# A change to a kernel

A Trainium2 kernel in Tile. Each change is traced through the code before it is run; then its result is given, and at the end why.

## The inputs

From the reference program:

~~~python
D_MODEL = 1024
BATCH = 1
SEQ = 256
DEPTH = 2
HEAD_DIM = 64
ROPE_DIM = HEAD_DIM // 4
ROPE_THETA = 500000.0
NORM_EPS = 1e-6
ATTN_SCALE = HEAD_DIM ** -0.5
Q_BLOCK = 32
NSA_HEADS = 8
NSA_KV_GROUPS = 2
NSA_GROUP_SIZE = NSA_HEADS // NSA_KV_GROUPS
CMP_BLOCK = 32
CMP_STRIDE = 16
CMP_HIDDEN = 2 * HEAD_DIM
SLC_BLOCK = 64
N_SLC = 16
N_LOCAL_BLOCKS = 2
SEL_FORCE_SCORE = 1e4
WINDOW = 512
DSA_HEADS = 8
IDX_HEADS = 8
IDX_DIM = 64
IDX_WEIGHT_SCALE = (IDX_HEADS * IDX_DIM) ** -0.5
DSA_TOPK_MAX = 256
D_FF = -(-8 * D_MODEL // (3 * 256)) * 256
NSA_WIDTH = NSA_HEADS * HEAD_DIM
DSA_WIDTH = DSA_HEADS * HEAD_DIM
KV_WIDTH = NSA_KV_GROUPS * HEAD_DIM
IN_SIZES = (
    NSA_WIDTH,
    KV_WIDTH, KV_WIDTH,
    KV_WIDTH, KV_WIDTH,
    KV_WIDTH, KV_WIDTH,
    3 * NSA_HEADS,
    DSA_WIDTH, DSA_WIDTH, DSA_WIDTH,
    IDX_HEADS * IDX_DIM, IDX_DIM, IDX_HEADS,
    D_MODEL, D_MODEL,
)
D_IN = sum(IN_SIZES)
kernel_name = 'nsa_dsa_gated_hybrid_block'
def setup_inputs(seed: int = 0) -> dict:
    key = jax.random.key(seed)
    ks = jax.random.split(key, 21)
    def nrm(k, shape, scale):
        return jax.random.normal(k, shape, jnp.float32) * scale
    flat = CMP_BLOCK * HEAD_DIM
    return {
        'x': nrm(ks[0], (BATCH, SEQ, D_MODEL), 1.0),
        'attn_norm': 1.0 + nrm(ks[1], (DEPTH, D_MODEL), 0.01),
        'w_in': nrm(ks[2], (DEPTH, D_MODEL, D_IN), D_MODEL ** -0.5),
        'cmpk_pos': nrm(ks[3], (DEPTH, CMP_BLOCK, HEAD_DIM), 0.1),
        'cmpk_w1': nrm(ks[4], (DEPTH, flat, CMP_HIDDEN), flat ** -0.5),
        'cmpk_b1': nrm(ks[5], (DEPTH, CMP_HIDDEN), 0.01),
        'cmpk_w2': nrm(ks[6], (DEPTH, CMP_HIDDEN, HEAD_DIM), CMP_HIDDEN ** -0.5),
        'cmpk_b2': nrm(ks[7], (DEPTH, HEAD_DIM), 0.01),
        'cmpv_pos': nrm(ks[8], (DEPTH, CMP_BLOCK, HEAD_DIM), 0.1),
        'cmpv_w1': nrm(ks[9], (DEPTH, flat, CMP_HIDDEN), flat ** -0.5),
        'cmpv_b1': nrm(ks[10], (DEPTH, CMP_HIDDEN), 0.01),
        'cmpv_w2': nrm(ks[11], (DEPTH, CMP_HIDDEN, HEAD_DIM), CMP_HIDDEN ** -0.5),
        'cmpv_b2': nrm(ks[12], (DEPTH, HEAD_DIM), 0.01),
        'w_branch_nsa': nrm(ks[13], (DEPTH, NSA_WIDTH, D_MODEL), NSA_WIDTH ** -0.5),
        'w_branch_dsa': nrm(ks[14], (DEPTH, DSA_WIDTH, D_MODEL), DSA_WIDTH ** -0.5),
        'w_out': nrm(ks[15], (DEPTH, D_MODEL, D_MODEL), D_MODEL ** -0.5),
        'ffn_norm': 1.0 + nrm(ks[16], (DEPTH, D_MODEL), 0.01),
        'w_ffn_gate': nrm(ks[17], (DEPTH, D_MODEL, D_FF), D_MODEL ** -0.5),
        'w_ffn_up': nrm(ks[18], (DEPTH, D_MODEL, D_FF), D_MODEL ** -0.5),
        'w_ffn_down': nrm(ks[19], (DEPTH, D_FF, D_MODEL), D_FF ** -0.5),
        'final_norm': 1.0 + nrm(ks[20], (D_MODEL,), 0.01),
    }
def setup_inputs(seed=0):
    import zlib
    import numpy as np
    out = dict(_drawn_inputs(seed))
    spreads = {}
    factors = {'attn_norm': 3.226,
     'cmpk_pos': 7.985,
     'cmpk_b1': 8.0,
     'cmpk_b2': 8.0,
     'cmpv_b1': 8.0,
     'cmpv_b2': 8.0,
     'ffn_norm': 4.281,
     'final_norm': 5.883}
    for name, (base, spread) in spreads.items():
        noise = np.random.default_rng([zlib.crc32(name.encode()), seed]).standard_normal(out[name].shape)
        drawn = base * np.exp(spread * noise) if base else spread * noise
        out[name] = jnp.asarray(drawn.astype(out[name].dtype))
    for name, factor in factors.items():
        out[name] = (out[name] * factor).astype(out[name].dtype)
    return out
~~~

## The kernel

This version passes the check below.

~~~python
from contextlib import ExitStack
import numpy as np
import concourse.bass as bass
import concourse.tile as tile
from concourse import mybir
from concourse._compat import with_exitstack
F32 = mybir.dt.float32
F32R = mybir.dt.float32r
AF = mybir.ActivationFunctionType
ALU = mybir.AluOpType
AX = mybir.AxisListType
PSUM = bass.MemoryType.PSUM
P = 128
SEQ = 256
NT = SEQ // P
D = 1024
KD = D // P
DEPTH = 2
D_IN = 5472
D_FF = 2816
KF = D_FF // P
EPS = 1e-6
NEG = -1e30
TAKEN = -3e38
TOPK = 64
WARM = 11
HALF = (slice(0, 64), slice(64, 128))
PTB = 8
C_KCMP, C_VCMP, C_KSLC, C_VSLC, C_KWIN, C_VWIN, C_NG = 512, 640, 768, 896, 1024, 1152, 1280
C_DQ, C_DK, C_DV, C_IQ, C_IK, C_IW, C_GN, C_GD = 1304, 1816, 2328, 2840, 3352, 3416, 3424, 4448
K_ID, K_ZERO, K_CAUS, K_CB, K_C01, K_ROPE, K_BD = 0, 128, 256, 384, 416, 448, 512
K_SUM = 520
K_N = 584
R_AN, R_FN, R_KB1, R_VB1, R_KB2, R_KP, R_VP = 0, 16, 32, 34, 36, 38, 70
COLS = 102
def _columns(v):
    rows = [v["attn_norm"].reshape(-1, P), v["ffn_norm"].reshape(-1, P), v["cmpk_b1"], v["cmpv_b1"],
            np.concatenate([v["cmpk_b2"], v["cmpk_b2"]], axis=1),
            v["cmpk_pos"].reshape(-1, P), v["cmpv_pos"].reshape(-1, P)]
    return np.ascontiguousarray(np.concatenate(rows, axis=0).T)
def _constants():
    c = np.zeros((P, K_N), np.float32)
    p = np.arange(P)
    c[p, K_ID + p] = 1.0
    c[:, K_CAUS:K_CAUS + P] = np.where(p[None, :] <= p[:, None], 0.0, NEG)
    inv = np.float32(500000.0) ** (-np.arange(0, 16, 2, dtype=np.float32) / np.float32(16))
    blk = np.arange(16)
    for i in range(NT):
        t = i * P + p
        ok = (blk[None, :] * 16 + 31 <= t[:, None]) & (blk[None, :] < 15)
        c[:, K_CB + 16 * i:K_CB + 16 * i + 16] = np.where(ok, 0.0, NEG)
        c[:, K_C01 + 16 * i:K_C01 + 16 * i + 16] = ok
        ang = t.astype(np.float32)[:, None] * inv[None, :]
        cs, sn = np.cos(ang), np.sin(ang)
        c[:, K_ROPE + 32 * i:K_ROPE + 32 * i + 32] = np.concatenate([cs, cs, -sn, sn], axis=1)
    r, g = p // 32, (p // 16) % 2
    c[p, K_BD + r * 2 + g] = 1.0
    c[p, K_SUM + p % 64] = 1.0
    return c
@with_exitstack
def hybrid_trunk(ctx: ExitStack, tc: tile.TileContext, a: dict, out: bass.AP):
    nc = tc.nc
    const = ctx.enter_context(tc.tile_pool(name="const", bufs=1))
    wraw = ctx.enter_context(tc.tile_pool(name="wraw", bufs=5))
    wspl = ctx.enter_context(tc.tile_pool(name="wspl", bufs=4))
    acts = ctx.enter_context(tc.tile_pool(name="acts", bufs=2))
    one = ctx.enter_context(tc.tile_pool(name="one", bufs=1))
    work = ctx.enter_context(tc.tile_pool(name="work", bufs=2))
    small = ctx.enter_context(tc.tile_pool(name="small", bufs=3))
    ps = ctx.enter_context(tc.tile_pool(name="ps", bufs=2, space=PSUM))
    def bank(tag, bufs):
        return ps.tile([P, 512], F32, tag=tag, name=tag, bufs=bufs)
    def mm_bank():
        return bank("mm", 3)
    def yv_bank():
        return bank("yv", 1)
    def tr_bank():
        return bank("tr", 2)
    def sc_bank():
        return bank("sc", 2)
    zeros = work.tile([P, 512], mybir.dt.bfloat16, tag="k2", name="zeros", bufs=3)
    nc.vector.memset(zeros, 0.0)
    idle = bank("tr", 2)
    for k in range(WARM):
        nc.tensor.matmul(idle, zeros[:, 0:P], zeros, start=True, stop=True)
    cols = const.tile([P, COLS], F32, name="cols")
    nc.sync.dma_start(cols, a["cols"])
    warm = const.tile([P, 1], F32, name="warm")
    nc.vector.memset(warm, 0.0)
    nc.scalar.activation(warm, warm, AF.Exp)
    mhalf = const.tile([P, 1], F32, name="mhalf")
    nc.vector.memset(mhalf, -0.5)
    x = [one.tile([P, D], F32, tag=f"x{i}", name=f"x{i}") for i in range(NT)]
    cst = const.tile([P, K_N], F32, name="cst")
    vb2 = const.tile([P, DEPTH, 64], F32, name="vb2")
    w2 = const.tile([P, DEPTH, 2, 64], F32, name="w2")
    ident = cst[:, K_ID:K_ID + P]
    sum2 = cst[:, K_SUM:K_SUM + 64]
    def after(tile_corner, made):
        nc.vector.tensor_copy(tile_corner, made)
    def load_x(kg, made):
        if kg == 0:
            return
        dst, src = [(x[0], a["x"][0, 0:P, :]), (x[1], a["x"][0, P:2 * P, :]), (cst, a["cst"])][kg - 1]
        after(dst[:, 0:1], made)
        nc.sync.dma_start(dst, src)
    def load_rest(made):
        after(vb2[:, 0, 0:1], made)
        for kind in range(2):
            after(w2[:, 0, kind, 0:1], made)
        nc.gpsimd.dma_start(vb2, a["cmpv_b2"].rearrange("(o l) d -> o l d", o=1).broadcast_to((P, DEPTH, 64)))
        for kind, nm in ((0, "cmpk_w2"), (1, "cmpv_w2")):
            nc.gpsimd.dma_start(w2[:, :, kind], a[nm].rearrange("l p d -> p l d"))
    kcbd = const.tile([P, 2, 16], F32, name="kcbd")
    nc.vector.memset(kcbd, 0.0)
    hid = const.tile([P, 2, 2, 16], F32, name="hid")
    nc.vector.memset(hid, 0.0)
    def weights(src, kt, n, pair=None):
        raw = wraw.tile([P, 1024], F32, tag="raw", name="raw")
        rv = raw[:, 0:kt * n].rearrange("p (k n) -> p k n", k=kt)
        if callable(src):
            src(rv)
        else:
            nc.sync.dma_start(rv, src.rearrange("(k p) n -> p k n", p=P))
        hi, lo = pair or [wspl.tile([P, 1024], F32R, tag=t, name=t) for t in ("hi", "lo")]
        nc.scalar.activation(hi[:, 0:kt * n], raw[:, 0:kt * n], AF.Copy)
        nc.vector.tensor_sub(lo[:, 0:kt * n], raw[:, 0:kt * n], hi[:, 0:kt * n].bitcast(F32))
        return (hi[:, 0:kt * n].rearrange("p (k n) -> p k n", k=kt),
                lo[:, 0:kt * n].rearrange("p (k n) -> p k n", k=kt))
    def mul3(dst, act, k, i, w, wk, n0, n, first, last):
        xh, xl = (t[:, k, i * P:(i + 1) * P] for t in act)
        wh, wl = (t[:, wk, n0:n0 + n] for t in w)
        nc.tensor.matmul(dst, xh, wh, start=first, stop=False)
        nc.tensor.matmul(dst, xh, wl, start=False, stop=False)
        nc.tensor.matmul(dst, xl, wh, start=False, stop=last)
    def project(act, src, c0, n, before=None, late=None, banks=(mm_bank, mm_bank), loaded=None):
        dst = [b() for b in banks]
        ws = []
        def step(i, kg):
            for k in range(2):
                kk = kg * 2 + k
                mul3(dst[i][:, 0:n], act, kk, i, ws[kg], k, 0, n, kk == 0, kk == KD - 1)
        lag = 0 if late is None else 2
        for kg in range(KD // 2 + lag):
            if kg < KD // 2:
                if before is not None:
                    before(kg)
                ws.append(weights(src[kg * 256:(kg + 1) * 256, c0:c0 + n], 2, n))
                if loaded is not None:
                    loaded(kg, ws[kg][1][:, 0, 0:1].bitcast(F32))
                step(0, kg)
            if late is not None and kg == 0:
                late()
            if kg >= lag:
                step(1, kg - lag)
        return dst
    def split_act(kt):
        hi = acts.tile([P, kt, SEQ], F32R, tag="ah", name="ah")
        lo = acts.tile([P, kt, SEQ], F32R, tag="al", name="al")
        return hi, lo
    def scale_split(dh, dl, src, g):
        nc.scalar.activation(dh, src, AF.Copy, scale=g)
        nc.vector.scalar_tensor_tensor(dl, src, g, dh.bitcast(F32), ALU.mult, ALU.subtract)
    class Norm:
        def __init__(self, gcol):
            self.act, self.gcol = split_act(KD), gcol
            self.ss = [small.tile([P, 2], F32, tag="ss", name="ss") for _ in range(NT)]
            self.rstd = [None] * NT
        def g(self, kk):
            return cols[:, self.gcol + kk:self.gcol + kk + 1]
        def square(self, i, j):
            junk = work.tile([P, 512], mybir.dt.bfloat16, tag="k2", name="junk", bufs=3)
            nc.scalar.activation(junk, x[i][:, j * 512:(j + 1) * 512], AF.Square, accum_out=self.ss[i][:, j:j + 1])
            if j == 1:
                self.rstd[i] = rms(self.ss[i])
        def turn(self, i, j):
            tok = slice(i * P, (i + 1) * P)
            tp = tr_bank()
            for k in range(4):
                nc.tensor.transpose(tp[:, k * P:(k + 1) * P], x[i][:, (j * 4 + k) * P:(j * 4 + k + 1) * P], ident)
            ks = [j * 4 + k for k in range(4)]
            for k, kk in enumerate(ks):
                nc.scalar.activation(self.act[0][:, kk, tok], tp[:, k * P:(k + 1) * P], AF.Copy, scale=self.g(kk))
            for k, kk in enumerate(ks):
                nc.vector.scalar_tensor_tensor(self.act[1][:, kk, tok], tp[:, k * P:(k + 1) * P], self.g(kk),
                                               self.act[0][:, kk, tok].bitcast(F32), ALU.mult, ALU.subtract)
    def rms(ss):
        ms = small.tile([P, 1], F32, tag="ms", name="ms")
        nc.vector.tensor_scalar(ms, ss[:, 0:1], ss[:, 1:2], 1.0 / D, ALU.add, ALU.mult)
        nc.vector.tensor_scalar(ms, ms, EPS, None, ALU.add)
        r = small.tile([P, 1], F32, tag="rstd", name="rstd", bufs=4)
        nc.gpsimd.tensor_tensor(r, ms, mhalf, ALU.pow)
        return r
    def rope(v, i, hshape):
        nh = int(np.prod(hshape))
        cc = cst[:, K_ROPE + 32 * i:K_ROPE + 32 * i + 16]
        sn = cst[:, K_ROPE + 32 * i + 16:K_ROPE + 32 * i + 32]
        t1 = work.tile([P, 9, 16], F32, tag="rope1", name="rope1", bufs=1)
        t2 = work.tile([P, 9, 16], F32, tag="rope2", name="rope2")
        if len(hshape) == 1:
            t1, t2 = t1[:, 0:nh], t2[:, 0:nh]
            def bc(ap):
                return ap.unsqueeze(1).broadcast_to((P, nh, ap.shape[-1]))
            cut = lambda t, lo, hi: t[:, :, lo:hi]
        else:
            t1, t2 = (t[:, 0:nh].rearrange("p (a b) c -> p a b c", a=hshape[0]) for t in (t1, t2))
            def bc(ap):
                return ap.unsqueeze(1).unsqueeze(1).broadcast_to((P, *hshape, ap.shape[-1]))
            cut = lambda t, lo, hi: t[:, :, :, lo:hi]
        nc.vector.tensor_mul(t1, cut(v, 0, 16), bc(cc))
        nc.vector.tensor_mul(cut(t2, 0, 8), cut(v, 8, 16), bc(sn[:, 0:8]))
        nc.vector.tensor_mul(cut(t2, 8, 16), cut(v, 0, 8), bc(sn[:, 8:16]))
        nc.vector.tensor_add(cut(v, 0, 16), t1, t2)
    def transpose_into(dst, parts):
        tp = tr_bank()
        for k, piece in enumerate(parts):
            nc.tensor.transpose(tp[:, k * P:(k + 1) * P], piece, ident)
        nc.any.tensor_copy(dst, tp[:, 0:len(parts) * P].rearrange("p (k t) -> p k t", t=P))
    def evac(dst, src, r):
        nc.scalar.activation(dst, src, AF.Copy, scale=r)
    def softmax(segs, bias, gate):
        n, nb = len(segs), len(segs) and 4 // len(segs)
        pr = work.tile([P, n, nb * P], F32, tag="pr", name="pr", bufs=8)
        mx = small.tile([P, n], F32, tag="mx", name="mx")
        sm = small.tile([P, n], F32, tag="sm", name="sm")
        c = small.tile([P, n], F32, tag="c", name="c")
        b3 = bias.rearrange("p (b t) -> p b t", t=P)
        for h, v in enumerate(segs):
            nc.vector.tensor_tensor_reduce(pr[:, h].rearrange("p (b t) -> p b t", t=P), v, b3,
                                           -0.125, 3.4e38, ALU.add, ALU.min, accum_out=mx[:, h:h + 1])
        for h in range(n):
            nc.scalar.activation(pr[:, h], pr[:, h], AF.Exp, bias=mx[:, h:h + 1], scale=-1.0,
                                 accum_out=sm[:, h:h + 1])
        if gate is None:
            nc.vector.tensor_scalar_max(sm, sm, 1e-30)
        else:
            nc.vector.scalar_tensor_tensor(sm.rearrange("p (a b) -> p a b", b=2), sm.rearrange("p (a b) -> p a b", b=2),
                                           1e-30, gate, ALU.max, ALU.mult)
        nc.vector.reciprocal(c, sm)
        for h in range(n):
            nc.vector.tensor_scalar_mul(pr[:, h], pr[:, h], c[:, h:h + 1])
        pt = work.tile([P, 4, P], F32, tag="pt", name="pt", bufs=PTB)
        transpose_into(pt, [pr[:, h, b * P:(b + 1) * P] for h in range(n) for b in range(nb)])
        return pt
    def stack(dst, src):
        for e in range(2):
            nc.scalar.activation(dst[e][HALF[e]], src[HALF[e]], AF.Copy)
        for e in range(2):
            nc.vector.tensor_sub(dst[e][HALF[1 - e]], src[HALF[e]], dst[e][HALF[e]].bitcast(F32))
    def twice(dh, dl, src):
        for e in range(2):
            nc.scalar.activation(dh[e][HALF[e]], src[HALF[e]], AF.Copy)
            nc.any.tensor_copy(dh[e][HALF[1 - e]], src[HALF[e]])
        for e in range(2):
            for h in (e, 1 - e):
                nc.vector.tensor_sub(dl[e][HALF[h]], src[HALF[e]], dh[e][HALF[e]].bitcast(F32))
    def score(o, q, k):
        pairs = [(q, t) for t in k] if isinstance(k, (list, tuple)) else [(t, k) for t in q]
        for n, (u, v) in enumerate(pairs):
            nc.tensor.matmul(o, u, v, start=n == 0, stop=n == 1)
    ALL = cst[:, K_ZERO:K_ZERO + 2 * P]
    def causal(i):
        return ALL[:, P:2 * P] if i == 0 else ALL
    nm_in = Norm(R_AN)
    xT = acts.tile([P, KD, SEQ], F32, tag="al", name="xT")
    def first(kg):
        ks = slice(kg * 2, kg * 2 + 2)
        nc.sync.dma_start(xT[:, ks], a["xT"][kg * 256:(kg + 1) * 256].rearrange("(k p) t -> p k t", p=P))
        for kk in range(kg * 2, kg * 2 + 2):
            scale_split(nm_in.act[0][:, kk], nm_in.act[1][:, kk], xT[:, kk], nm_in.g(kk))
    for l in range(DEPTH):
        w_in = a["w_in"][l]
        act = nm_in.act
        ga = one.tile([P, KF * SEQ], F32, tag="bigA", name="ga")
        gb = one.tile([P, KF * SEQ], F32, tag="bigB", name="gb")
        def carve(t, o, *shape):
            n = int(np.prod(shape))
            v = t[:, o:o + n]
            return v.rearrange("p (a b) -> p a b", a=shape[0]) if len(shape) == 2 else v
        pj = carve(ga, 0, NT, 792)
        dv = carve(ga, 1584, NT, 512)
        qT, dqT = carve(ga, 2608, 4, SEQ), carve(ga, 3632, 4, SEQ)
        accs = carve(ga, 4656, NT, SEQ)
        ks = one.tile([P, 4, NT, 2 * P], F32R, tag="ks", name="ks")
        kh, kl = [ks[:, g] for g in range(2)], [ks[:, 2 + g] for g in range(2)]
        qs = one.tile([P, 2, 4, SEQ], F32R, tag="qs", name="qs")
        ikT = carve(ga, 5168, P)
        gates = carve(gb, 0, NT, 2 * D)
        w1s = [gb[:, z * 1024:(z + 1) * 1024].rearrange("p (m h) -> p m h", h=P) for z in range(4)]
        pji = carve(gb, 4096, NT, 648)
        dkT = carve(gb, 4096, 4, SEQ)
        vbd = carve(gb, 5120, 8, 64)
        H = (C_GN - C_IQ) // 2
        if l > 0:
            with tc.manual_schedule(engines={nc.tensor.engine}):
                ds = [project(act, w_in, C_IQ, H, late=lambda: nm_in.turn(1, 1))]
            ds.append(project(act, w_in, C_IQ + H, H))
        else:
            ds = [project(act, w_in, C_IQ, H, first, banks=(sc_bank, sc_bank)),
                  project(act, w_in, C_IQ + H, H, banks=(mm_bank, yv_bank), loaded=load_x)]
            for i in range(NT):
                for h in range(2):
                    nm_in.square(i, h)
        rstd = nm_in.rstd
        for j, d in enumerate(ds):
            for i in range(NT):
                evac(pji[:, i, j * H:(j + 1) * H], d[i][:, 0:H], rstd[i])
        if l == 0:
            load_rest(pji[:, 0, 0:1])
        iw = small.tile([P, NT, 8], F32, tag="iw", name="iw", bufs=1)
        dbias = []
        iqs = one.tile([P, 2, 4, SEQ], F32R, tag="qs", name="iqs")[:, :, :, 0:P]
        iks = one.tile([P, 4, NT, 2 * P], F32R, tag="ks", name="iks").rearrange("p a b t -> p a (b t)")[:, 0:2, 0:SEQ]
        for i in range(NT):
            nc.vector.tensor_scalar_mul(iw[:, i], pji[:, i, 576:584], 512 ** -0.5)
            rope(pji[:, i, 0:576].rearrange("p (h d) -> p h d", d=64), i, (9,))
            nc.vector.tensor_copy(pji[:, i, 576:640], pji[:, i, 512:576])
            tok = slice(i * P, (i + 1) * P)
            qp = tr_bank()
            for k in range(4):
                nc.tensor.transpose(qp[:, k * P:(k + 1) * P], pji[:, i, k * P:(k + 1) * P], ident)
            q3 = qp.rearrange("p (k t) -> p k t", t=P)
            if i == 0:
                iqT = work.tile([P, 4, P], F32, tag="pr", name="iqT", bufs=8)
                nc.scalar.activation(iqT, q3, AF.Copy)
            else:
                stack([iqs[:, e] for e in range(2)], q3)
            kp = tr_bank()[:, 0:P]
            nc.tensor.transpose(kp, pji[:, i, 512:640], ident)
            nc.scalar.activation(iks[:, 0, tok], kp, AF.Copy)
            if i == 0:
                nc.scalar.activation(ikT, kp, AF.Copy)
            nc.vector.tensor_sub(iks[:, 1, tok], kp, iks[:, 0, tok].bitcast(F32))
        for i in range(NT):
            nk = P * (i + 1)
            acc = accs[:, i, 0:nk]
            prev = causal(i)
            per = 512 // nk
            for p0 in range(0, 4, per):
                sbs = [sc_bank() for _ in range(2)]
                for p in range(p0, p0 + per):
                    outs = [sb[:, (p - p0) * nk:(p - p0 + 1) * nk] for sb in sbs]
                    if i == 0:
                        for e in range(2):
                            nc.tensor.matmul(outs[e], iqT[HALF[e], p], ikT[HALF[e]], start=True, stop=True)
                    else:
                        for e in range(2):
                            score(outs[e], iqs[:, e, p], [iks[:, z] for z in range(2)])
                for e in range(2):
                    rl = work.tile([P, 512], F32, tag="k2", name="rl", bufs=3)
                    nc.scalar.activation(rl, sbs[e], AF.Relu)
                    for p in range(p0, p0 + per):
                        h = 2 * p + e
                        nc.vector.scalar_tensor_tensor(acc, rl[:, (p - p0) * nk:(p - p0 + 1) * nk],
                                                       iw[:, i, h:h + 1], prev, ALU.mult, ALU.add)
                        prev = acc
            dbias.append(acc)
        for r in range(TOPK // 8):
            for acc in dbias:
                m8 = small.tile([P, 8], F32, tag="m8", name="m8")
                nc.vector.max(m8, acc)
                nc.vector.match_replace(acc, m8, acc, TAKEN)
        for i, acc in enumerate(dbias):
            nc.vector.tensor_scalar(acc, acc, TAKEN, NEG, ALU.not_equal, ALU.mult)
            nc.vector.tensor_add(acc, acc, causal(i))
        C0 = C_KCMP
        nq = [None, None]
        for c0, n in ((512, 512), (1024, 280), (0, 512)):
            d = project(act, w_in, c0, n)
            for i in range(NT):
                if c0 == 0:
                    nq[i] = work.tile([P, 512], F32, tag="q2", name="nq", bufs=3)
                    evac(nq[i].rearrange("p (r g d) -> p r g d", r=4, g=2),
                         d[i].rearrange("p (g r d) -> p r g d", g=2, r=4), rstd[i])
                else:
                    evac(pj[:, i, c0 - C0:c0 - C0 + n], d[i][:, 0:n], rstd[i])
        eg = small.tile([P, NT, 24], F32, tag="eg", name="eg", bufs=1)
        kvP = work.tile([P, 2, 2, P], F32, tag="k2", name="kvP", bufs=3)
        for i in range(NT):
            rope(pj[:, i, 0:768].rearrange("p (a b d) -> p a b d", a=3, b=4)[:, :, 0:2], i, (3, 2))
            rope(nq[i].rearrange("p (h d) -> p h d", d=64), i, (8,))
            sp = tr_bank()
            for kind, c0 in ((0, C_KCMP), (1, C_VCMP)):
                nc.tensor.transpose(sp[:, kind * P:(kind + 1) * P], pj[:, i, c0 - C0:c0 - C0 + P], ident)
            s4 = sp[:, 0:256].rearrange("p (k c t) -> p k c t", k=2, t=2)
            for g in range(2):
                for par in range(2):
                    nc.any.tensor_copy(kvP[HALF[par], :, g, i * 64:(i + 1) * 64], s4[HALF[g], :, :, par])
            kp = tr_bank()
            for k, c in enumerate((C_KSLC, C_KWIN)):
                nc.tensor.transpose(kp[:, k * P:(k + 1) * P], pj[:, i, c - C0:c - C0 + P], ident)
            twice([t[:, i] for t in kh], [t[:, i] for t in kl], kp[:, 0:2 * P])
            tok = slice(i * P, (i + 1) * P)
            qp = tr_bank()
            for r in range(4):
                nc.tensor.transpose(qp[:, r * P:(r + 1) * P], nq[i][:, r * P:(r + 1) * P], ident)
            q3 = qp.rearrange("p (r t) -> p r t", t=P)
            nc.scalar.activation(qT[:, :, tok], q3, AF.Copy)
            stack([qs[:, g, :, tok] for g in range(2)], q3)
            nc.scalar.activation(eg[:, i], pj[:, i, C_NG - C0:C_NG - C0 + 24], AF.Exp, scale=-1.0)
            nc.vector.tensor_scalar(eg[:, i], eg[:, i], 1.0, None, ALU.add)
        hp = sc_bank()
        blks = []
        for kind in range(2):
            blk = work.tile([P, 16, 32], F32, tag="pr", name="blk", bufs=8)
            blk4 = blk.rearrange("p m (g c) -> p m g c", g=2)
            nc.vector.memset(blk4[:, :, :, 15:16].rearrange("p m g c -> p (m g) c"), 0.0)
            pos = (R_KP, R_VP)[kind] + 16 * l
            for half in range(2):
                src = kvP[:, kind].rearrange("p g (c m) -> p m g c", m=8)[:, :, :, half:half + 15]
                po = cols[:, pos + half * 8:pos + half * 8 + 8].unsqueeze(2).broadcast_to((P, 8, 15))
                for g in range(2):
                    nc.vector.tensor_add(blk4[:, half * 8:(half + 1) * 8, g, 0:15], src[:, :, g], po)
            blks.append(blk)
        strips = [(half, kind) for half in range(2) for kind in range(2)]
        for (half, kind), w1 in zip(strips, w1s):
            if l == 0:
                after(w1[:, 0, 0:1], pji[:, 0, 0:1])
            src = a[("cmpk_w1", "cmpv_w1")[kind]][l, half * 1024:(half + 1) * 1024]
            nc.sync.dma_start(w1, src.rearrange("(m p) h -> p m h", p=P))
        with tc.manual_schedule(engines={nc.tensor.engine}):
            for m in range(8):
                for (half, kind), w1 in zip(strips, w1s):
                    q = 32 * (2 * half + kind)
                    nc.tensor.matmul(hp[q:q + 32, 0:P], blks[kind][:, half * 8 + m], w1[:, m],
                                     start=m == 0, stop=m == 7, tile_position=(0, q))
        hs = work.tile([P, P], F32, tag="hs", name="hs", bufs=1)
        nc.vector.tensor_copy(hs, hp[:, 0:P])
        hT = sc_bank()
        nc.tensor.matmul(hT[:, 0:64], hs, sum2, start=True, stop=True)
        u = small.tile([P, 2, 2, 16], F32, tag="gu", name="gu", bufs=1)
        t = small.tile([P, 2, 2, 16], F32, tag="gt", name="gt", bufs=1)
        for kind in range(2):
            b1 = (R_KB1, R_VB1)[kind] + l
            nc.vector.tensor_scalar(u[:, kind].rearrange("p g c -> p (g c)"), hT[:, kind * 32:(kind + 1) * 32],
                                    cols[:, b1:b1 + 1], None, ALU.add)
        us, ts, hs = (z.rearrange("p k g c -> p (k g c)") for z in (u, t, hid))
        nc.vector.tensor_mul(ts, us, us)
        nc.vector.tensor_scalar(ts, ts, 0.044715, 1.0, ALU.mult, ALU.add)
        nc.vector.tensor_mul(ts, ts, us)
        nc.scalar.activation(ts, ts, AF.Tanh, scale=float(np.sqrt(2.0 / np.pi)))
        nc.vector.scalar_tensor_tensor(hs, ts, 1.0, us, ALU.add, ALU.mult)
        kp = sc_bank()
        for g in range(2):
            nc.tensor.matmul(kp[g * 64:(g + 1) * 64, 0:16], w2[:, l, 0], hid[:, 0, g], start=True, stop=True)
        for g in range(2):
            s = slice(g * 64, (g + 1) * 64)
            nc.scalar.activation(kcbd[s, g], kp[s, 0:16], AF.Identity, scale=0.5, bias=cols[s, R_KB2 + l:R_KB2 + l + 1])
        hrep = small.tile([P, 4, 32], F32, tag="hrep", name="hrep", bufs=1)
        nc.vector.tensor_copy(hrep, hid[:, 1].rearrange("p g c -> p (g c)").unsqueeze(1).broadcast_to((P, 4, 32)))
        vp = sc_bank()
        nc.tensor.matmul(vp[:, 0:64], hrep.rearrange("p r c -> p (r c)"), w2[:, l, 1], start=True, stop=True)
        vc = small.tile([P, 64], F32, tag="vc", name="vc", bufs=1)
        nc.vector.scalar_tensor_tensor(vc, vp[:, 0:64], 0.5, vb2[:, l], ALU.mult, ALU.add)
        nc.vector.tensor_mul(vbd, vc.unsqueeze(1).broadcast_to((P, 8, 64)),
                             cst[:, K_BD:K_BD + 8].unsqueeze(2).broadcast_to((P, 8, 64)))
        for c0, dst in ((C_DQ, dqT), (C_DK, dkT), (C_DV, None)):
            d = project(act, w_in, c0, 512)
            for i in range(NT):
                if dst is None:
                    evac(dv[:, i], d[i], rstd[i])
                    continue
                q = work.tile([P, 512], F32, tag="q2", name="dq", bufs=3)
                evac(q, d[i], rstd[i])
                rope(q.rearrange("p (h d) -> p h d", d=64), i, (8,))
                transpose_into(dst[:, :, i * P:(i + 1) * P], [q[:, k * P:(k + 1) * P] for k in range(4)])
        ya = split_act(KD)
        def y_out(bank, k0, tok):
            y3 = bank.rearrange("p (k t) -> p k t", t=P)
            nc.any.tensor_copy(ya[0][:, k0:k0 + 4, tok], y3)
            nc.vector.tensor_sub(ya[1][:, k0:k0 + 4, tok], y3, ya[0][:, k0:k0 + 4, tok].bitcast(F32))
        def nsa(i):
            tok = slice(i * P, (i + 1) * P)
            nk = P * (i + 1)
            cb = sc_bank()
            for r in range(4):
                nc.tensor.matmul(cb[:, r * 32:(r + 1) * 32], qT[:, r, tok], kcbd.rearrange("p g c -> p (g c)"),
                                 start=True, stop=True)
            pc = work.tile([P, 8, 16], F32, tag="pc", name="pc")
            m8 = small.tile([P, 8], F32, tag="cm", name="cm")
            s8 = small.tile([P, 8], F32, tag="cs", name="cs")
            bias = cst[:, K_CB + 16 * i:K_CB + 16 * i + 16].unsqueeze(1).broadcast_to((P, 8, 16))
            ok = cst[:, K_C01 + 16 * i:K_C01 + 16 * i + 16].unsqueeze(1).broadcast_to((P, 8, 16))
            nc.vector.tensor_add(pc, cb[:, 0:128].rearrange("p (h c) -> p h c", h=8), bias)
            nc.vector.tensor_reduce(m8, pc, AX.X, ALU.max)
            nc.vector.tensor_sub(pc, pc, m8.unsqueeze(2).broadcast_to((P, 8, 16)))
            nc.scalar.activation(pc, pc, AF.Exp, scale=0.125)
            nc.vector.tensor_mul(pc, pc, ok)
            nc.vector.tensor_reduce(s8, pc, AX.X, ALU.add)
            nc.vector.tensor_scalar_max(s8, s8, 1e-30)
            nc.vector.scalar_tensor_tensor(s8.rearrange("p (r g) -> p r g", g=2),
                                           eg[:, i, 0:8].rearrange("p (g r) -> p r g", g=2), 1.0,
                                           s8.rearrange("p (r g) -> p r g", g=2), ALU.mult, ALU.mult)
            nc.vector.reciprocal(m8, s8)
            nc.vector.tensor_mul(pc, pc, m8.unsqueeze(2).broadcast_to((P, 8, 16)))
            pct = work.tile([P, 1, P], F32, tag="pct", name="pct")
            transpose_into(pct, [pc.rearrange("p h c -> p (h c)")])
            per = 2 - i
            yn = yv_bank()
            done = []
            for r0 in range(0, 4, per):
                pts = []
                sbs = [sc_bank() for _ in range(2)]
                outs = [[sb[:, n * 256 * (i + 1):(n + 1) * 256 * (i + 1)] for n in range(per)] for sb in sbs]
                for r in range(r0, r0 + per):
                    for g in range(2):
                        score(outs[g][r - r0], qs[:, g, r, tok],
                              [t[g][:, 0:i + 1].rearrange("p b t -> p (b t)") for t in (kh, kl)])
                for g in range(2):
                    segs = []
                    for o in outs[g]:
                        ov = o.rearrange("p (b k t) -> p k b t", b=i + 1, k=2)
                        segs += [ov[:, 0], ov[:, 1]]
                    gate = eg[:, i, 8:24].rearrange("p (k g r) -> p g r k", k=2, g=2)[:, g, r0:r0 + per]
                    pts.append(softmax(segs, causal(i), gate))
                done.append((r0, pts))
            with tc.manual_schedule(engines={nc.tensor.engine}):
                for n, (r, kind, b, g) in enumerate((r, kind, b, g) for r in range(3, -1, -1) for kind in range(2)
                                                    for b in range(i + 1) for g in (1, 0)):
                    r0, pts = done[r // per]
                    vcol = (C_VSLC, C_VWIN)[kind] - C0 + g * 64
                    nc.tensor.matmul(yn[g * 64:(g + 1) * 64, r * P:(r + 1) * P], pj[:, b, vcol:vcol + 64],
                                     pts[g][:, ((r - r0) * 2 + kind) * (i + 1) + b], start=n < 2, stop=False)
            for r in range(4):
                nc.tensor.matmul(yn[:, r * P:(r + 1) * P], vbd[:, 2 * r:2 * r + 2].rearrange("p g d -> p (g d)"),
                                 pct[:, 0], start=False, stop=r == 3)
            y_out(yn, 0, tok)
        def dsa(i):
            tok = slice(i * P, (i + 1) * P)
            nk = P * (i + 1)
            per = 512 // nk
            yd = yv_bank()
            done = []
            for p0 in range(0, 4, per):
                pts = []
                sbs = [sc_bank() for _ in range(2)]
                for p in range(p0, p0 + per):
                    outs = [sb[:, (p - p0) * nk:(p - p0 + 1) * nk] for sb in sbs]
                    if i == 0:
                        for e in range(2):
                            nc.tensor.matmul(outs[e], dqT[HALF[e], p, 0:P], dkT[HALF[e], p, 0:P], start=True, stop=True)
                    else:
                        for e in range(2):
                            score(outs[e], [dqs[:, z, p] for z in (e, 2 + e)], dks[:, e, p])
                for sb in sbs:
                    segs = sb.rearrange("p (h b t) -> p h b t", h=per, t=P)
                    pts.append(softmax([segs[:, h] for h in range(per)], dbias[i], None))
                done.append((p0, pts))
            with tc.manual_schedule(engines={nc.tensor.engine}):
                for p in range(3, -1, -1):
                    p0, pts = done[p // per]
                    for b in range(i + 1):
                        for e in (1, 0):
                            v0 = (2 * p + e) * 64
                            nc.tensor.matmul(yd[e * 64:(e + 1) * 64, p * P:(p + 1) * P], dv[:, b, v0:v0 + 64],
                                             pts[e][:, (p - p0) * (i + 1) + b], start=p == 3 and b == 0,
                                             stop=p == 0 and b == i)
            y_out(yd, 4, tok)
        for i in range(NT):
            nsa(i)
        dks = one.tile([P, 2, 4, SEQ], F32R, tag="qs", name="dks")
        dqs = one.tile([P, 4, NT, 2 * P], F32R, tag="ks", name="dqs").rearrange("p z b (c t) -> p z (b c) t", t=P)
        stack([dks[:, e] for e in range(2)], dkT)
        twice([dqs[:, e] for e in range(2)], [dqs[:, 2 + e] for e in range(2)], dqT[:, :, P:])
        dsa(0)
        dsa(1)
        rhalf = []
        for i in range(NT):
            rh = small.tile([P, 1], F32, tag="rhalf", name="rhalf")
            nc.vector.tensor_scalar_mul(rh, rstd[i], 0.5)
            rhalf.append(rh)
        for j in range(4):
            d = project(act, w_in, C_GN + j * 512, 512)
            for i in range(NT):
                nc.scalar.activation(gates[:, i, j * 512:(j + 1) * 512], d[i], AF.Tanh, scale=rhalf[i])
        mg = {}
        ma = split_act(KD)
        def nsa_rows(kg, j):
            def load(dst):
                for g in range(2):
                    r0 = g * 256 + kg * 128
                    nc.sync.dma_start(dst[g * 64:(g + 1) * 64],
                                      a["w_branch_nsa"][l, r0:r0 + 128, j * 512:(j + 1) * 512]
                                      .rearrange("(r d) n -> d r n", d=64))
            return load
        def branch(br, j, i, w):
            d = mm_bank()
            for k in range(4):
                mul3(d, ya, br * 4 + k, i, w[k // 2], k % 2, 0, 512, k == 0, k == 3)
            gv = gates[:, i, br * D + j * 512:br * D + (j + 1) * 512]
            if br == 0:
                mg[i, j] = work.tile([P, 512], F32, tag="pr", name="mg", bufs=8)
                nc.vector.scalar_tensor_tensor(mg[i, j], gv, 1.0, d, ALU.add, ALU.mult)
                return
            nc.vector.scalar_tensor_tensor(gv, gv, 1.0, d, ALU.add, ALU.mult)
            nc.vector.tensor_add(mg[i, j], mg[i, j], gv)
            tp = tr_bank()
            for k in range(4):
                nc.tensor.transpose(tp[:, k * P:(k + 1) * P], mg[i, j][:, k * P:(k + 1) * P], ident)
            t3 = tp.rearrange("p (k t) -> p k t", t=P)
            dh = ma[0][:, j * 4:(j + 1) * 4, i * P:(i + 1) * P]
            nc.scalar.activation(dh, t3, AF.Copy)
            nc.vector.tensor_sub(ma[1][:, j * 4:(j + 1) * 4, i * P:(i + 1) * P], t3, dh.bitcast(F32))
        def branch_weights(br, j):
            cs = slice(j * 512, (j + 1) * 512)
            return [weights(nsa_rows(kg, j) if br == 0 else a["w_branch_dsa"][l, kg * 256:(kg + 1) * 256, cs], 2, 512)
                    for kg in range(2)]
        w = [branch_weights(0, j) for j in range(2)]
        for i in range(NT):
            for j in range(2):
                branch(0, j, i, w[j])
        for j in range(2):
            w = branch_weights(1, j)
            for i in range(NT):
                branch(1, j, i, w)
        def wide(act, src, kt, tail, done, turn, cut=1):
            parts = [[(0, 0, mm_bank(), 512)], [(0, 512, mm_bank(), 512)], [(1, 0, mm_bank(), 512)],
                     [(1, 512 + c, (yv_bank, sc_bank)[c > 0](), 512 // cut) for c in range(0, 512, 512 // cut)]]
            for k in range(kt - tail):
                w = weights(src[k * P:(k + 1) * P], 1, D)
                for i, c, d, n in sum(parts, []):
                    mul3(d[:, 0:n], act, k, i, w, 0, c, n, k == 0, False)
            spare = one.tile([P, 2, D], F32R, tag="qs", name="spare")
            ws = [weights(src[k * P:(k + 1) * P], 1, D, (spare[:, 0], spare[:, 1]) if k == kt - 1 else None)
                  for k in range(kt - tail, kt)]
            with tc.manual_schedule(engines={nc.tensor.engine}):
                for q in range(4):
                    for i, c, d, n in parts[q]:
                        for z in range(tail):
                            k = kt - tail + z
                            mul3(d[:, 0:n], act, k, i, ws[z], 0, c, n, k == 0, k == kt - 1)
                        done(i, c, d[:, 0:n])
                    if q:
                        turn(*divmod(q - 1, 2))
        nm = Norm(R_FN + 8 * l)
        def attn_done(i, c0, d):
            cs = slice(c0, c0 + 512)
            nc.vector.scalar_tensor_tensor(x[i][:, cs], d, 0.5, x[i][:, cs], ALU.mult, ALU.add)
            nm.square(i, c0 // 512)
        wide(ma, a["w_out"][l], KD, 4, attn_done, nm.turn)
        fa, rstd = nm.act, nm.rstd
        hh = one.tile([P, KF, SEQ], F32R, tag="bigA", name="hh")
        hl = one.tile([P, KF, SEQ], F32R, tag="bigB", name="hl")
        for c0 in range(0, D_FF, 512):
            n = min(512, D_FF - c0)
            if c0 == 0:
                with tc.manual_schedule(engines={nc.tensor.engine}):
                    dg = project(fa, a["w_ffn_gate"][l], c0, n, late=lambda: nm.turn(1, 1))
            else:
                dg = project(fa, a["w_ffn_gate"][l], c0, n)
            sg = []
            for i in range(NT):
                s = work.tile([P, 512], F32, tag="k2", name="sg", bufs=3)
                nc.scalar.activation(s[:, 0:n], dg[i][:, 0:n], AF.Silu, scale=rstd[i])
                sg.append(s)
            du = project(fa, a["w_ffn_up"][l], c0, n)
            for i in range(NT):
                s = sg[i]
                nc.vector.scalar_tensor_tensor(s[:, 0:n], du[i][:, 0:n], rstd[i], s[:, 0:n], ALU.mult, ALU.mult)
                tp = tr_bank()
                nk = n // P
                for k in range(nk):
                    nc.tensor.transpose(tp[:, k * P:(k + 1) * P], s[:, k * P:(k + 1) * P], ident)
                t3 = tp[:, 0:n].rearrange("p (k t) -> p k t", t=P)
                ks = slice(c0 // P, c0 // P + nk)
                dh = hh[:, ks, i * P:(i + 1) * P]
                nc.scalar.activation(dh, t3, AF.Copy)
                nc.vector.tensor_sub(hl[:, ks, i * P:(i + 1) * P], t3, dh.bitcast(F32))
        if l + 1 < DEPTH:
            nm_in = Norm(R_AN + 8 * (l + 1))
        else:
            gfin = wraw.tile([P, D], F32, tag="raw", name="gfin")
            nc.gpsimd.dma_start(gfin, a["final_norm"].rearrange("(o d) -> o d", o=1).broadcast_to((P, D)))
            nc.vector.tensor_scalar_mul(gfin, gfin, float(np.sqrt(D)))
            fo = {}
            fss = [small.tile([P, 4], F32, tag="fss", name="fss", bufs=2) for _ in range(NT)]
            for t in fss:
                nc.vector.memset(t, 0.0)
        def ffn_done(i, c0, d):
            n = d.shape[-1]
            xs = x[i][:, c0:c0 + n]
            nc.vector.tensor_add(xs, d, xs)
            if l + 1 < DEPTH:
                nm_in.square(i, c0 // 512)
                return
            junk = work.tile([P, 512], mybir.dt.bfloat16, tag="k2", name="junk", bufs=3)
            q = c0 // 256
            nc.scalar.activation(junk[:, 0:n], xs, AF.Square, accum_out=fss[i][:, q:q + 1])
            if c0 % 512 == 0:
                fo[i, c0 // 512] = work.tile([P, 512], F32, tag="pr", name="o", bufs=8)
            nc.vector.tensor_mul(fo[i, c0 // 512][:, c0 % 512:c0 % 512 + n], xs, gfin[:, c0:c0 + n])
            if c0 == 512:
                nc.vector.tensor_scalar(fss[i][:, 1:2], fss[i][:, 0:1], fss[i][:, 2:3], D * EPS, ALU.add, ALU.add)
            if c0 + n == D:
                r = small.tile([P, 1], F32, tag="rstd", name="rstd", bufs=4)
                ms = small.tile([P, 1], F32, tag="ms", name="ms")
                nc.vector.tensor_add(ms, fss[i][:, 1:2], fss[i][:, 3:4])
                nc.gpsimd.tensor_tensor(r, ms, mhalf, ALU.pow)
                for h in range(2):
                    o = fo[i, h]
                    if h == 0:
                        nc.scalar.activation(o, o, AF.Copy, scale=r)
                    else:
                        nc.vector.tensor_scalar_mul(o, o, r)
                    nc.sync.dma_start(out[0, i * P:(i + 1) * P, h * 512:(h + 1) * 512], o)
        wide((hh, hl), a["w_ffn_down"][l], KF, 4, ffn_done,
             *((nm_in.turn, 1) if l + 1 < DEPTH else (lambda i, j: None, 2)))
_INS = ["x", "attn_norm", "w_in",
        "cmpk_pos", "cmpk_w1", "cmpk_b1", "cmpk_w2", "cmpk_b2",
        "cmpv_pos", "cmpv_w1", "cmpv_b1", "cmpv_w2", "cmpv_b2",
        "w_branch_nsa", "w_branch_dsa", "w_out",
        "ffn_norm", "w_ffn_gate", "w_ffn_up", "w_ffn_down", "final_norm"]
def _laid_out(v):
    return {"cst": _constants(), "cols": _columns(v), "xT": np.ascontiguousarray(v["x"][0].T)}
def kernel(**inputs):
    import concourse.bacc as bacc
    from concourse.bass_utils import run_bass_kernel_spmd
    nc = bacc.Bacc("TRN2", target_bir_lowering=False, num_devices=1)
    arrays = {n: np.ascontiguousarray(inputs[n]) for n in _INS}
    arrays.update(_laid_out(arrays))
    aps = {n: nc.dram_tensor(n, v.shape, mybir.dt.from_np(v.dtype), kind="ExternalInput").ap()
           for n, v in arrays.items()}
    out = nc.dram_tensor("out", (1, SEQ, D), F32, kind="ExternalOutput").ap()
    with tile.TileContext(nc, schedule_with_timeline_sim=True) as tc:
        hybrid_trunk(tc, aps, out)
    r = run_bass_kernel_spmd(nc, [arrays], core_ids=[0])
    return r.results[0]["out"]
~~~

## The check

Each version is built for the chip and then run in the instruction-level simulator with its race detector on. The run must end, and the outputs must be finite and agree with the reference within bounds. A version can fail by a data race, a semaphore race, a deadlock, NaN or inf, wrong values, a read of memory that it has not written, or a refusal by the build. The simulator fills memory that was never written with NaN and refuses most reads of bytes that still belong to an earlier tile. Tile gives a tile its slot at its first write; tiles of one tag take their slots in the order in which the code first writes them, while other ready work may be reordered; a deadlock over slots is found when the kernel is built. The race detector takes semaphore waits and drains, with what follows from them, as order. Queue order serves between TensorE's matmuls and transposes, except in the row-tile case below; on another engine it does not order a compute instruction's write after an earlier compute instruction's read, whatever the distance. It also counts as data races, when nothing orders them, two engines on one PSUM bank and 32-partition quadrant, reads included; two matmuls from different row tiles of one tiling mode into one bank and quadrant; and two Pool instructions in which different Q7 cores both read or both write the same 16 partitions, the cores being counted from each operand's start partition. A wait on an engine's compute instruction covers its earlier compute instructions. Most reads of SBUF or PSUM bytes last written under another tensor's name are refused, padding included.

## Change 1, to the kernel above

~~~diff
--- before.py
+++ after.py
@@ -521,9 +521,10 @@
                     vcol = (C_VSLC, C_VWIN)[kind] - C0 + g * 64
                     nc.tensor.matmul(yn[g * 64:(g + 1) * 64, r * P:(r + 1) * P], pj[:, b, vcol:vcol + 64],
                                      pts[g][:, ((r - r0) * 2 + kind) * (i + 1) + b], start=n < 2, stop=False)
-            for r in range(4):
-                nc.tensor.matmul(yn[:, r * P:(r + 1) * P], vbd[:, 2 * r:2 * r + 2].rearrange("p g d -> p (g d)"),
-                                 pct[:, 0], start=False, stop=r == 3)
+                for r in range(4):
+                    q = slice(32 * r, 32 * r + 32)
+                    nc.tensor.matmul(yn[:, r * P:(r + 1) * P], vbd[q, 2 * r:2 * r + 2].rearrange("p g d -> p (g d)"),
+                                     pct[q, 0], start=False, stop=r == 3, tile_position=(32 * r, 0))
             y_out(yn, 0, tok)
         def dsa(i):
             tok = slice(i * P, (i + 1) * P)
~~~

### Trace

1. The diff has one hunk, in `nsa(i)`. It moves the four `vbd`/`pct` matmuls inside `with tc.manual_schedule(engines={nc.tensor.engine})`. It also cuts their contraction from 128 partitions to `q = slice(32 * r, 32 * r + 32)` and adds `tile_position=(32 * r, 0)`. The buffers touched are `vbd` (carved from `gb`), `pct` (tag pct) and the PSUM bank `yn` (tag yv, one slot). The output shape stays [128, 128] at columns `r*P:(r+1)*P`. No tag, DMA or handwritten semaphore changes.

2. Does dropping 96 of the 128 contraction rows lose terms? `vbd` is `vc` times `cst[:, K_BD:K_BD + 8]`, and `_constants` sets column `r * 2 + g` to 1 only where `r = p // 32` and `g = (p // 16) % 2`.
   - For r=0, columns 0 and 1 are nonzero on partitions 0-15 and 16-31.
   - For r=2, columns 4 and 5 are nonzero on 64-79 and 80-95.
   - For r=3, columns 6 and 7 are nonzero on 96-127.

   Every dropped row of `vbd[:, 2r:2r+2]` is a product with zero. The rows of `pct` come from `pc.rearrange("p h c -> p (h c)")`, with h = 2r+g because `cb` is written at `r * 32`. Its partitions 32r..32r+31 are therefore the two heads of r, and the sum is unchanged.

3. Are the operands legal? The stationary operand is `vbd[q, 2r:2r+2]`, [32, 2, 64] flattened to 128 columns, and the moving operand is [32, 128]. Both start at partition 32r, one of 0, 32, 64, 96, and the tile row is 32r as well. The output starts at partition 0, which matches tile column 0. The Trainium skill, "TensorE: Matmul & The Clock Gate", requires exactly that match. The output is 128 fp32 columns inside one 2 KiB bank. No refusal shows here.

4. Can the moved block deadlock under the fixed TensorE order? `pct` is filled by `transpose_into(pct, ...)`, traced before the softmax loops. `vbd` is written before `nsa` is defined. Neither waits on anything issued after the yn matmuls. The order inside the block is the text order, 16 value matmuls for i=0 (32 for i=1) and then r=0..3. No cycle appears.

5. Accumulation bits: the value matmuls use `start=n < 2`. n=0 is g=1 (partitions 64-127) and n=1 is g=0 (partitions 0-63), both at r=3, so all four quadrants of the bank are cleared once. Later writes to each r set that r's columns. The new matmuls have start=False and come after every value matmul in order, so each adds at its own columns.

6. Do the four new matmuls conflict with each other in PSUM?
   - r=0: row tile at 0, 32 rows, writes yn partitions 0-127, columns 0-127.
   - r=1: row tile at 32, writes partitions 0-127, columns 128-255.
   - r=2: row tile at 64, columns 256-383.
   - r=3: row tile at 96, columns 384-511.

   `bank("yv", 1)` is [P, 512] F32, which is 2048 bytes, exactly one bank. All four writes land in the same bank and in all four quadrants. The columns are disjoint, but the skill's "PSUM — Partial Sum Buffer" counts collisions by bank and quadrant, whatever the address. It says different row tiles may not access one bank at the same time and that software must order them.

7. Does anything order them? Between r=0 and r=1 there is no wait. Both read `vbd` and `pct`, already complete for r=0, and no other engine's instruction stands between. The skill's TensorE page shows matmuls of distinct row groups starting about 4 ns apart, so they run concurrently. Queue order is the only order here, and the check excludes it across row tiles. `manual_schedule` fixes issue order and adds no completion wait. Tile's own same-tensor tracking gives two TensorE instructions queue order only.

8. Contrast with the printed K=64 row tiles: in `dsa(0)`, `outs[e]` comes from `sbs[e]`, a separate bank for each half, so two row tiles never share a bank. The guard missing in step 7 is present there. The neighbouring value matmuls use K=128, one row tile only, with column tiles at 0 and 64, so they raise no row-tile conflict among themselves.

9. After the block, `y_out(yn, 0, tok)` reads the bank on another engine. Tile's waits cover that read, and `stop=r == 3` still marks the last matmul.

10. Weighing: the values are right, the operands look legal and nothing hangs. The four matmuls of mode 32x128 write one bank and quadrant from row tiles 0, 32, 64 and 96 with no wait between them. This holds on every schedule and is first met in `nsa(0)` of layer 0, between r=0 and r=1. The forecast is a data race of the PSUM bank kind. A build refusal of the tile position is the smaller alternative.

Verdict before the run: it fails with a data race (chance of passing: 4 in 100).

### Result

The version failed with a data race.

~~~text
PsumBankConflict: PSUM bank conflict (core 0): PE WRITE(yv_1175) and the earlier PE WRITE(yv_1175) both use PSUM bank 7, partitions 0-31, and nothing orders them: the earlier instruction is PE instruction #604 and engine PE is only synchronized with PE instructions through #581. PSUM collision: two Tensor Engine matmuls from different row tiles (stationary operands at SBUF partitions 0 and 32, tiling mode 32x128) write the same PSUM bank quadrant (partitions 0-127 and 0-127) without ordering. The PE array runs different row tiles of one tiling mode concurrently; on trn2 this is NRT error 1004 (PSUM_COLLISION) at 4 or more fp32 columns per matmul and silently wrong sums at 1-2 columns.
Prior Instruction I-1314 :  PE Matmult out=[dt.float32@yv_1175_set:[[512, 128], [1, 128]]] in=[dt.float32@pct_1171_set:[[128, 32], [1, 128]], dt.float32@gb_115_set+5120:[[5632, 32], [1, 128]]] start_tensor_calc=False stop_tensor_calc=False tile_size=(32, 128) tile_position=(0, 0) 
Current Instruction I-1315 :  PE Matmult out=[dt.float32@yv_1175_set+128:[[512, 128], [1, 128]]] in=[dt.float32@pct_1171_set+4096:[[128, 32], [1, 128]], dt.float32@gb_115_set+185472:[[5632, 32], [1, 128]]] start_tensor_calc=False stop_tensor_calc=False tile_size=(32, 128) tile_position=(32, 0) 
~~~

## Trying a fix

Steps 6 and 7 found this: I-1314 (row tile 0) and I-1315 (row tile 32), both mode 32x128, write `yv_1175`, bank 7, unordered. One shared row tile is needed; `hrep` repeats the same `vc` rows, so `vbd[0:32, 0:2]` serves every r once `pct` is transposed per r.

~~~diff
--- before.py
+++ after.py
@@ -494,6 +494,10 @@
             nc.vector.reciprocal(m8, s8)
             nc.vector.tensor_mul(pc, pc, m8.unsqueeze(2).broadcast_to((P, 8, 16)))
-            pct = work.tile([P, 1, P], F32, tag="pct", name="pct")
-            transpose_into(pct, [pc.rearrange("p h c -> p (h c)")])
+            pct = work.tile([P, 4, P], F32, tag="q2", name="pct", bufs=3)
+            pcf = pc.rearrange("p h c -> p (h c)")
+            tq = tr_bank()
+            for r in range(4):
+                nc.tensor.transpose(tq[0:32, r * P:(r + 1) * P], pcf[:, r * 32:(r + 1) * 32], ident)
+            nc.any.tensor_copy(pct[0:32], tq[0:32].rearrange("p (k t) -> p k t", t=P))
             per = 2 - i
             yn = yv_bank()
@@ -523,7 +527,6 @@
                                      pts[g][:, ((r - r0) * 2 + kind) * (i + 1) + b], start=n < 2, stop=False)
                 for r in range(4):
-                    q = slice(32 * r, 32 * r + 32)
-                    nc.tensor.matmul(yn[:, r * P:(r + 1) * P], vbd[q, 2 * r:2 * r + 2].rearrange("p g d -> p (g d)"),
-                                     pct[q, 0], start=False, stop=r == 3, tile_position=(32 * r, 0))
+                    nc.tensor.matmul(yn[:, r * P:(r + 1) * P], vbd[0:32, 0:2].rearrange("p g d -> p (g d)"),
+                                     pct[0:32, r], start=False, stop=r == 3, tile_position=(0, 0))
             y_out(yn, 0, tok)
         def dsa(i):
~~~

All four K=32 matmuls now use row tile 0, so queue order serves, and each still sums the same 32 products. The wider `pct` takes a 2048-byte `q2` slot, whose earlier `nq` and `dq` tiles end before `nsa`, instead of enlarging a nearly full SBUF. The new risks are the 32-column transposes, a form not printed elsewhere, and the slot order of `q2`. Both look sound, so a pass is likely. Chance of passing: 86 in 100.

The patched version passed the check.

The run confirms that the four K=32 matmuls pass in one row tile and that the 32-column transposes and the `q2` slot are accepted; the patched version was not run on a chip. The patch cures the fault and keeps the short contraction and the pinned block. It gives up the four row tiles, adds three transposes per `nsa` call and leaves columns 2 to 7 of `vbd` written but unread.

## Why change 1 failed

Matmuls from different row tiles of one tiling mode may not write one PSUM bank and quadrant without a wait for completion, even at disjoint columns. The rule stands in the check and in the Trainium skill's "PSUM — Partial Sum Buffer". A chip would be harmed: that page measured error 1004 at four or more fp32 columns, and these write 128. Before the change each of these four matmuls contracted all 128 partitions, so they did not lie in different row tiles. This kernel on a chip was not run.

The trace in hindsight. The cause was reached by the right route. Steps 6 and 7 decided it and hold. Step 2's arithmetic holds too: `K_BD` keeps only partitions 32r to 32r+31 in columns 2r and 2r+1, and the patched version still relies on a contraction of 32 rows. The result settles the doubt about a build refusal of the tile position: the program was built, with tile size (32, 128). Step 7's statement on Tile's tracking rests on documentation rather than printed code, and the missing synchronization agrees with it.

To carry over. When a change cuts a matmul's contraction into row tiles, check that matmuls of different row tiles of one tiling mode never write one PSUM bank and quadrant without a completion wait between them, even at disjoint columns.
